# A change to a kernel

A Trainium2 kernel in Tile. Each change is traced through the code before it is run; then its result is given, and at the end why.

## The reference

~~~python
import numpy as np
def setup_inputs():
    batch, seq, hidden, n_heads = (16, 512, 768, 12)
    head_dim = hidden // n_heads
    return {'x': np.random.randn(batch, seq, hidden).astype(np.float32), 'weight': np.random.randn(hidden, hidden).astype(np.float32), 'cos': np.random.randn(seq, head_dim).astype(np.float32), 'sin': np.random.randn(seq, head_dim).astype(np.float32), 'n_heads': n_heads}
def reference(x: np.ndarray, weight: np.ndarray, cos: np.ndarray, sin: np.ndarray, n_heads: int) -> np.ndarray:
    batch, seq, hidden = x.shape
    head_dim = hidden // n_heads
    y = np.matmul(x, weight)
    y = y.reshape(batch, seq, n_heads, head_dim)
    y1, y2 = (y[..., :head_dim // 2].copy(), y[..., head_dim // 2:].copy())
    cos_exp = cos[np.newaxis, :, np.newaxis, :].copy()
    sin_exp = sin[np.newaxis, :, np.newaxis, :].copy()
    cos1, cos2 = (cos_exp[..., :head_dim // 2].copy(), cos_exp[..., head_dim // 2:].copy())
    sin1, sin2 = (sin_exp[..., :head_dim // 2].copy(), sin_exp[..., head_dim // 2:].copy())
    out1 = y1 * cos1 - y2 * sin1
    out2 = y2 * cos2 + y1 * sin2
    out = np.concatenate([out1, out2], axis=-1)
    return out.reshape(batch, seq, hidden).astype(np.float32)
import numpy as _np_drawn
_drawn = setup_inputs
def setup_inputs():
    _np_drawn.random.seed(54217700)
    return _drawn()
~~~

## The kernel

This version passes the check below.

~~~python
from contextlib import ExitStack
import numpy as np
import concourse.bass as bass
import concourse.tile as tile
from concourse import mybir
from concourse.bass import ds, ts
from concourse._compat import with_exitstack
FP32 = mybir.dt.float32
FP16 = mybir.dt.float16
MULT = mybir.AluOpType.mult
ADD = mybir.AluOpType.add
@with_exitstack
def kernel_body(
    ctx: ExitStack,
    tc: tile.TileContext,
    x: bass.AP,
    weight: bass.AP,
    cos: bass.AP,
    sin: bass.AP,
    n_heads: int,
    out: bass.AP,
):
    nc = tc.nc
    P = nc.NUM_PARTITIONS
    B, S, H = x.shape
    NH = int(n_heads)
    D = H // NH
    HD = D // 2
    NKT = H // P
    NMB = B * S // P
    SB = S // P
    NSPLIT = [(0, 512), (512, H - 512)]
    HALVES = [(0, H // 2), (H // 2, H // 2)]
    FIRST = 3
    AHEAD = 8
    xf = x.rearrange("b s h -> (b s) h")
    of = out.rearrange("b s h -> (b s) h")
    konst = ctx.enter_context(tc.tile_pool(name="konst", bufs=1))
    ident = konst.tile([P, P], FP16)
    cos_sb = konst.tile([P, SB, D], FP32)
    tee_sb = konst.tile([P, SB, D], FP32)
    w_raw = konst.tile([P, NKT, H], FP32)
    w_sb = konst.tile([P, NKT, H], FP16)
    xpool = ctx.enter_context(tc.tile_pool(name="xpool", bufs=AHEAD + 3))
    cpool = ctx.enter_context(tc.tile_pool(name="cpool", bufs=4))
    tpool = ctx.enter_context(tc.tile_pool(name="tpool", bufs=FIRST + 2))
    rpool = ctx.enter_context(tc.tile_pool(name="rpool", bufs=4))
    opool = ctx.enter_context(tc.tile_pool(name="opool", bufs=5))
    pt_pool = ctx.enter_context(tc.tile_pool(name="pt", bufs=2, space=bass.MemoryType.PSUM))
    py_pool = ctx.enter_context(tc.tile_pool(name="py", bufs=3, space=bass.MemoryType.PSUM))
    xss, x16, xTT, psys, ovs = {}, {}, {}, {}, {}
    def copy(eng, o, i_):
        if eng is nc.scalar:
            eng.copy(out=o, in_=i_)
        else:
            eng.tensor_copy(out=o, in_=i_)
    def load(i):
        xss[i] = xpool.tile([P, H], FP32, tag="xs", name="xs")
        nc.sync.dma_start(out=xss[i], in_=xf[ts(i, P), :])
    wv = weight.rearrange("(kt p) n -> p kt n", p=P)
    def load_w(kt):
        nc.sync.dma_start(out=w_raw[:, kt], in_=wv[:, kt])
    def cast_w(kt):
        nc.vector.tensor_copy(out=w_sb[:, kt], in_=w_raw[:, kt])
    def cast(i, eng):
        x16[i] = cpool.tile([P, H], FP16, tag="xc", name="xc")
        copy(eng, x16[i], xss.pop(i))
    def transpose(i, eng):
        xc = x16.pop(i)
        pt = pt_pool.tile([P, NKT, P], FP16, tag="pt", name="pt")
        for kt in range(NKT):
            nc.tensor.transpose(pt[:, kt, :], xc[:, ts(kt, P)], ident)
        xTT[i] = tpool.tile([P, NKT, P], FP16, tag="xT", name="xT")
        copy(eng, xTT[i], pt)
    def mm(i, kt, parts=NSPLIT):
        if i not in psys:
            psys[i] = py_pool.tile([P, 2, 512], FP32, tag="psy", name="psy").rearrange(
                "p b n -> p (b n)"
            )
        for noff, nsz in parts:
            nc.tensor.matmul(
                psys[i][:, ds(noff, nsz)],
                xTT[i][:, kt, :],
                w_sb[:, kt, ds(noff % H, nsz)],
                start=(kt == 0),
                stop=(kt == NKT - 1),
            )
    def rope(i, c0, n, ps, add_eng):
        sb = i % SB
        nh = n // D
        tv = rpool.tile([P, H], FP32, tag="tv", name="tv")[:, :n]
        qv = rpool.tile([P, H], FP32, tag="qv", name="qv")[:, :n]
        nc.vector.tensor_tensor(
            out=tv.rearrange("p (h d) -> p h d", d=D),
            in0=ps.rearrange("p (h d) -> p h d", d=D),
            in1=cos_sb[:, sb, :].unsqueeze(1).broadcast_to((P, nh, D)),
            op=MULT,
        )
        nc.vector.tensor_tensor(
            out=qv.rearrange("p (h t d) -> p h t d", t=2, d=HD),
            in0=ps.rearrange("p (h t d) -> p h t d", t=2, d=HD)[:, :, ::-1, :],
            in1=tee_sb[:, sb, :].rearrange("p (t d) -> p t d", t=2)
            .unsqueeze(1).broadcast_to((P, nh, 2, HD)),
            op=MULT,
        )
        ov = ovs[i]
        add_eng.tensor_tensor(out=ov[:, ds(c0, n)], in0=tv, in1=qv, op=ADD)
    def rope_whole(i):
        ovs[i] = opool.tile([P, H], FP32, tag="ov", name="ov")
        rope(i, 0, H, psys.pop(i)[:, 0:H], nc.gpsimd)
    def store(i):
        nc.scalar.dma_start(out=of[ts(i, P), :], in_=ovs.pop(i))
    id_dram = nc.inline_tensor(np.eye(P, dtype=np.float16), name="identity")
    nc.scalar.dma_start(out=ident, in_=id_dram.ap())
    load(0)
    load_w(0)
    load_w(1)
    load(1)
    load_w(2)
    nc.scalar.dma_start(out=cos_sb, in_=cos.rearrange("(sb p) d -> p sb d", p=P))
    nc.scalar.dma_start(out=tee_sb, in_=sin.rearrange("(sb p) d -> p sb d", p=P))
    load_w(3)
    load(2)
    load_w(4)
    load_w(5)
    for i in range(FIRST, AHEAD):
        load(i)
    cast(0, nc.vector)
    transpose(0, nc.vector)
    for kt in (0, 1):
        cast_w(kt)
        mm(0, kt)
    cast(1, nc.scalar)
    transpose(1, nc.scalar)
    mm(1, 0)
    mm(1, 1)
    for kt in (2, 3):
        cast_w(kt)
        mm(0, kt)
        mm(1, kt)
    cast(2, nc.scalar)
    transpose(2, nc.scalar)
    nc.vector.tensor_scalar_mul(
        out=tee_sb[:, :, 0:HD], in0=tee_sb[:, :, 0:HD], scalar1=-1.0
    )
    for kt in range(4):
        mm(2, kt)
    for kt in (4, 5):
        cast_w(kt)
        if kt == 5:
            cast(3, nc.scalar)
            transpose(3, nc.scalar)
        for i in range(FIRST):
            mm(i, kt)
            if kt == 5:
                rope_whole(i)
                xTT.pop(i)
    cast(4, nc.scalar)
    for i in range(FIRST, NMB):
        if i + AHEAD - FIRST < NMB:
            load(i + AHEAD - FIRST)
        if i + 2 < NMB:
            cast(i + 2, nc.scalar) if i + 2 > 4 else None
        if i + 1 < NMB:
            transpose(i + 1, nc.scalar)
        if i < NMB - 1:
            for kt in range(NKT):
                mm(i, kt)
            rope_whole(i)
            store(i - 3)
    i = NMB - 1
    ovs[i] = opool.tile([P, H], FP32, tag="ov", name="ov")
    for n, (c0, sz) in enumerate(HALVES):
        for kt in range(NKT):
            if i not in psys:
                psys[i] = py_pool.tile([P, 2, 512], FP32, tag="psy", name="psy")
            nc.tensor.matmul(
                psys[i][:, n, 0:sz],
                xTT[i][:, kt, :],
                w_sb[:, kt, ds(c0, sz)],
                start=(kt == 0),
                stop=(kt == NKT - 1),
            )
    for j in range(NMB - 4, NMB - 1):
        store(j)
    for n, (c0, sz) in enumerate(HALVES):
        rope(i, c0, sz, psys[i][:, n, 0:sz], nc.vector)
        nc.sync.dma_start(out=of[ts(i, P), ds(c0, sz)], in_=ovs[i][:, ds(c0, sz)])
_INS = ['x', 'weight', 'cos', 'sin', 'n_heads']
_OUTS = [((16, 512, 768), 'float32')]
_NUMBERS = {'n_heads': 12}
def kernel(**inputs):
    import numpy as _np
    import concourse.bacc as _bacc
    import concourse.tile as _tile
    from concourse import mybir as _mybir
    from concourse.bass_utils import run_bass_kernel_spmd as _run
    nc = _bacc.Bacc("TRN2", target_bir_lowering=False, num_devices=1)
    arrays, args = {}, []
    for name in _INS:
        if name in _NUMBERS:
            args.append(_NUMBERS[name])
            continue
        a = _np.ascontiguousarray(inputs[name])
        if a.dtype.kind in "iu":
            a = a.astype(_np.int64)
        arrays[f"in_{name}_dram"] = a
        args.append(nc.dram_tensor(f"in_{name}_dram", a.shape, _mybir.dt.from_np(a.dtype), kind="ExternalInput").ap())
    for i, (shape, dtype) in enumerate(_OUTS):
        dt = _mybir.dt.from_np(_np.dtype(dtype))
        args.append(nc.dram_tensor(f"out_{i}_dram", shape, dt, kind="ExternalOutput").ap())
    with _tile.TileContext(nc) as tc:
        kernel_body(tc, *args)
    r = _run(nc, [arrays], core_ids=[0])
    got = tuple(r.results[0][f"out_{i}_dram"] for i in range(len(_OUTS)))
    return got[0]
~~~

## The check

Each version is built for the chip and then run in the instruction-level simulator with its race detector on. The run must end, and the outputs must be finite and agree with the reference within bounds. A version can fail by a data race, a semaphore race, a deadlock, NaN or inf, wrong values, a read of memory that it has not written, or a refusal by the build. The simulator fills memory that was never written with NaN and refuses most reads of bytes that still belong to an earlier tile. Tile gives a tile its slot at its first write; tiles of one tag take their slots in the order in which the code first writes them, while other ready work may be reordered; a deadlock over slots is found when the kernel is built.

## Change 1, to the kernel above

~~~diff
--- before.py
+++ after.py
@@ -26,65 +26,74 @@
     NH = int(n_heads)
     D = H // NH
     HD = D // 2
-    NKT = H // P
+    R = 32
+    NQ = P // R
+    KQ = H // NQ
+    NT = KQ // (2 * R)
     NMB = B * S // P
     SB = S // P
     NSPLIT = [(0, 512), (512, H - 512)]
     HALVES = [(0, H // 2), (H // 2, H // 2)]
-    FIRST = 3
-    AHEAD = 8
-    xf = x.rearrange("b s h -> (b s) h")
     of = out.rearrange("b s h -> (b s) h")
     konst = ctx.enter_context(tc.tile_pool(name="konst", bufs=1))
-    ident = konst.tile([P, P], FP16)
     cos_sb = konst.tile([P, SB, D], FP32)
     tee_sb = konst.tile([P, SB, D], FP32)
-    w_raw = konst.tile([P, NKT, H], FP32)
-    w_sb = konst.tile([P, NKT, H], FP16)
-    xpool = ctx.enter_context(tc.tile_pool(name="xpool", bufs=AHEAD + 3))
-    cpool = ctx.enter_context(tc.tile_pool(name="cpool", bufs=4))
-    tpool = ctx.enter_context(tc.tile_pool(name="tpool", bufs=FIRST + 2))
+    w_raw = konst.tile([P, NT, 2, H], FP32)
+    w_sb = konst.tile([P, NT, 2, H], FP16)
+    xpool = ctx.enter_context(tc.tile_pool(name="xpool", bufs=3))
+    cpool = ctx.enter_context(tc.tile_pool(name="cpool", bufs=2))
+    tpool = ctx.enter_context(tc.tile_pool(name="tpool", bufs=2))
     rpool = ctx.enter_context(tc.tile_pool(name="rpool", bufs=4))
     opool = ctx.enter_context(tc.tile_pool(name="opool", bufs=5))
-    pt_pool = ctx.enter_context(tc.tile_pool(name="pt", bufs=2, space=bass.MemoryType.PSUM))
-    py_pool = ctx.enter_context(tc.tile_pool(name="py", bufs=3, space=bass.MemoryType.PSUM))
+    py_pool = ctx.enter_context(tc.tile_pool(name="py", bufs=4, space=bass.MemoryType.PSUM))
+    NJ = S // R
     xss, x16, xTT, psys, ovs = {}, {}, {}, {}, {}
-    def copy(eng, o, i_):
-        if eng is nc.scalar:
-            eng.copy(out=o, in_=i_)
-        else:
-            eng.tensor_copy(out=o, in_=i_)
-    def load(i):
-        xss[i] = xpool.tile([P, H], FP32, tag="xs", name="xs")
-        nc.sync.dma_start(out=xss[i], in_=xf[ts(i, P), :])
-    wv = weight.rearrange("(kt p) n -> p kt n", p=P)
-    def load_w(kt):
-        nc.sync.dma_start(out=w_raw[:, kt], in_=wv[:, kt])
-    def cast_w(kt):
-        nc.vector.tensor_copy(out=w_sb[:, kt], in_=w_raw[:, kt])
-    def cast(i, eng):
-        x16[i] = cpool.tile([P, H], FP16, tag="xc", name="xc")
-        copy(eng, x16[i], xss.pop(i))
-    def transpose(i, eng):
-        xc = x16.pop(i)
-        pt = pt_pool.tile([P, NKT, P], FP16, tag="pt", name="pt")
-        for kt in range(NKT):
-            nc.tensor.transpose(pt[:, kt, :], xc[:, ts(kt, P)], ident)
-        xTT[i] = tpool.tile([P, NKT, P], FP16, tag="xT", name="xT")
-        copy(eng, xTT[i], pt)
-    def mm(i, kt, parts=NSPLIT):
+    def load(b, j0=0, nj=NJ):
+        if b not in xss:
+            xss[b] = xpool.tile([P, NJ, KQ], FP32, tag="xs", name="xs")
+        for q in range(NQ):
+            nc.sync.dma_start(
+                out=xss[b][ts(q, R), j0 : j0 + nj, :],
+                in_=x[b, ds(j0 * R, nj * R), ts(q, KQ)].rearrange("(j r) k -> r j k", r=R),
+            )
+    def load_w(t):
+        for q in range(NQ):
+            nc.scalar.dma_start(
+                out=w_raw[ts(q, R), t],
+                in_=weight[ds(q * KQ + t * 2 * R, 2 * R), :].rearrange(
+                    "(r e) n -> r e n", e=2
+                ),
+            )
+    def prepare(b, g0=0, ng=SB, eng=None):
+        if b not in x16:
+            x16[b] = cpool.tile([P, SB, NT, NQ, 2 * R], FP16, tag="xc", name="xc")
+            xTT[b] = tpool.tile([P, SB, NT, NQ, 2 * R], FP16, tag="xT", name="xT")
+        for g in range(g0, g0 + ng):
+            src = xss[b][:, ts(g, NQ), :].rearrange("p j (t r) -> p t j r", t=NT)
+            if eng is nc.vector:
+                nc.vector.tensor_copy(out=x16[b][:, g], in_=src)
+            else:
+                nc.scalar.copy(out=x16[b][:, g], in_=src)
+        nc.vector.transpose(
+            out=xTT[b][:, ds(g0, ng)].bitcast(FP32).rearrange("p g t j r -> p (g t j r)"),
+            in_=x16[b][:, ds(g0, ng)].bitcast(FP32).rearrange("p g t j r -> p (g t j r)"),
+        )
+    def mm(i, t, parts=NSPLIT):
+        b, g = divmod(i, SB)
         if i not in psys:
             psys[i] = py_pool.tile([P, 2, 512], FP32, tag="psy", name="psy").rearrange(
                 "p b n -> p (b n)"
             )
-        for noff, nsz in parts:
-            nc.tensor.matmul(
-                psys[i][:, ds(noff, nsz)],
-                xTT[i][:, kt, :],
-                w_sb[:, kt, ds(noff % H, nsz)],
-                start=(kt == 0),
-                stop=(kt == NKT - 1),
-            )
+        xT = xTT[b].rearrange("p g t j (r e) -> p g t j r e", e=2)
+        for e in range(2):
+            for noff, nsz in parts:
+                nc.tensor.matmul(
+                    psys[i][:, ds(noff, nsz)],
+                    xT[:, g, t, :, :, e].rearrange("p j r -> p (j r)"),
+                    w_sb[:, t, e, ds(noff, nsz)],
+                    start=(t == 0 and e == 0),
+                    stop=(t == NT - 1 and e == 1),
+                )
     def rope(i, c0, n, ps, add_eng):
         sb = i % SB
         nh = n // D
@@ -110,81 +119,59 @@
         rope(i, 0, H, psys.pop(i)[:, 0:H], nc.gpsimd)
     def store(i):
         nc.scalar.dma_start(out=of[ts(i, P), :], in_=ovs.pop(i))
-    id_dram = nc.inline_tensor(np.eye(P, dtype=np.float16), name="identity")
-    nc.scalar.dma_start(out=ident, in_=id_dram.ap())
-    load(0)
-    load_w(0)
-    load_w(1)
-    load(1)
-    load_w(2)
+    for g in range(SB):
+        load(0, g * NQ, NQ)
+        if g < NT:
+            load_w(g)
     nc.scalar.dma_start(out=cos_sb, in_=cos.rearrange("(sb p) d -> p sb d", p=P))
     nc.scalar.dma_start(out=tee_sb, in_=sin.rearrange("(sb p) d -> p sb d", p=P))
-    load_w(3)
+    load(1)
     load(2)
-    load_w(4)
-    load_w(5)
-    for i in range(FIRST, AHEAD):
-        load(i)
-    cast(0, nc.vector)
-    transpose(0, nc.vector)
-    for kt in (0, 1):
-        cast_w(kt)
-        mm(0, kt)
-    cast(1, nc.scalar)
-    transpose(1, nc.scalar)
-    mm(1, 0)
-    mm(1, 1)
-    for kt in (2, 3):
-        cast_w(kt)
-        mm(0, kt)
-        mm(1, kt)
-    cast(2, nc.scalar)
-    transpose(2, nc.scalar)
+    for g in range(NT):
+        prepare(0, g, 1, nc.scalar)
+        for e in range(2):
+            nc.vector.tensor_copy(out=w_sb[:, g, e], in_=w_raw[:, g, e])
+        for t in range(g):
+            mm(g, t)
+        for i in range(g + 1):
+            mm(i, g)
     nc.vector.tensor_scalar_mul(
         out=tee_sb[:, :, 0:HD], in0=tee_sb[:, :, 0:HD], scalar1=-1.0
     )
-    for kt in range(4):
-        mm(2, kt)
-    for kt in (4, 5):
-        cast_w(kt)
-        if kt == 5:
-            cast(3, nc.scalar)
-            transpose(3, nc.scalar)
-        for i in range(FIRST):
-            mm(i, kt)
-            if kt == 5:
-                rope_whole(i)
-                xTT.pop(i)
-    cast(4, nc.scalar)
-    for i in range(FIRST, NMB):
-        if i + AHEAD - FIRST < NMB:
-            load(i + AHEAD - FIRST)
-        if i + 2 < NMB:
-            cast(i + 2, nc.scalar) if i + 2 > 4 else None
-        if i + 1 < NMB:
-            transpose(i + 1, nc.scalar)
-        if i < NMB - 1:
-            for kt in range(NKT):
-                mm(i, kt)
-            rope_whole(i)
-            store(i - 3)
+    prepare(0, NT, 1, nc.scalar)
+    for i in range(NT):
+        rope_whole(i)
+    for i in range(NT, NMB - 1):
+        b, g = divmod(i, SB)
+        if g == 2 and 0 < b < B - 2:
+            load(b + 2)
+        ready = i + 1 if i == NT else i + 2
+        for n in range(ready, i + 3):
+            if n < NMB:
+                prepare(*divmod(n, SB), 1)
+        for t in range(NT):
+            mm(i, t)
+        rope_whole(i)
+        store(i - 3)
     i = NMB - 1
     ovs[i] = opool.tile([P, H], FP32, tag="ov", name="ov")
+    ps = py_pool.tile([P, 2, 512], FP32, tag="psy", name="psy")
+    b, g = divmod(i, SB)
+    xT = xTT[b].rearrange("p g t j (r e) -> p g t j r e", e=2)
     for n, (c0, sz) in enumerate(HALVES):
-        for kt in range(NKT):
-            if i not in psys:
-                psys[i] = py_pool.tile([P, 2, 512], FP32, tag="psy", name="psy")
-            nc.tensor.matmul(
-                psys[i][:, n, 0:sz],
-                xTT[i][:, kt, :],
-                w_sb[:, kt, ds(c0, sz)],
-                start=(kt == 0),
-                stop=(kt == NKT - 1),
-            )
+        for t in range(NT):
+            for e in range(2):
+                nc.tensor.matmul(
+                    ps[:, n, 0:sz],
+                    xT[:, g, t, :, :, e].rearrange("p j r -> p (j r)"),
+                    w_sb[:, t, e, ds(c0, sz)],
+                    start=(t == 0 and e == 0),
+                    stop=(t == NT - 1 and e == 1),
+                )
     for j in range(NMB - 4, NMB - 1):
         store(j)
     for n, (c0, sz) in enumerate(HALVES):
-        rope(i, c0, sz, psys[i][:, n, 0:sz], nc.vector)
+        rope(i, c0, sz, ps[:, n, 0:sz], nc.vector)
         nc.sync.dma_start(out=of[ts(i, P), ds(c0, sz)], in_=ovs[i][:, ds(c0, sz)])
 _INS = ['x', 'weight', 'cos', 'sin', 'n_heads']
 _OUTS = [((16, 512, 768), 'float32')]
~~~

### Trace

1. The diff, in order.
   - Constants: `R=32`, `NQ=4`, `KQ=192`, `NT=3`, while `NKT`, `FIRST` and `AHEAD` go. `NMB=64`, `SB=4`, `NJ=16`.
   - Pools: `ident` and `pt` go. `w_raw`/`w_sb` become [128,3,2,768], `xs` has 3 slots, `xc` and `xT` 2 each, `psy` 4.
   - `load`, `load_w`: four DMAs of 32 partitions each.
   - `prepare`: a reordering cast into `x16`, then a VectorE 32x32 transpose through an FP32 view.
   - `mm`: takes `t` and loops over `e`, with a step-2 stationary operand.
   - Start-up, steady loop and last tile are rewritten.

2. Load layout. `xss[b][ts(q,R), j0:j0+nj, :]` receives `x[b, ...]` as `(j r) k -> r j k`. Partition 32q+r, slot j, column k holds x[b, 32j+r, 192q+k]. For b=0, g=2 the call is `load(0, 8, 4)`: tokens 256..383 into j=8..11, shape [32,4,192] on both sides. Four q values fill all 128 partitions. The last q reads columns 576..767, inside 768.

3. Weight layout. `ds(q*KQ + t*2*R, 2*R)` split as `(r e)` puts weight row 192q+64t+2r+e at partition 32q+r, position (t,e). The largest is 576+128+63=767. The six (t,e) planes and four q cover 768 rows once each.

4. Does the cast keep the order the transpose needs? `src` is `p t j r` of shape [128,3,4,64] with steps 64, 192, 1, which is three free dims, and `x16[b][:, g]` is [128,3,4,64]. So x16[32q+r, g, t, j, c] is x[b, 128g+32j+r, 192q+64t+c]. ScalarE and VectorE both read and write SBUF here. The counts agree.

5. Transpose. The FP32 view has last dim 32, so one g gives 3*4*32=384 columns, or 12 blocks wide. Both dimensions divide by 32. The Trainium skill's VectorE page says this path transposes 32x32 blocks independently, SBUF to SBUF. Block (q; t,j) sends word c' of partition r to word r of partition c'. A word is the fp16 pair 2c', 2c'+1, so xT[32q+c', g,t,j, 2r+e] is x[b, 128g+32j+r, 192q+64t+2c'+e].

6. Can a pair read as FP32 become NaN? That needs all eight exponent bits set, which are the upper fp16's five exponent bits and top three mantissa bits. Only an fp16 inf or NaN has those five set, and normal random inputs stay near single digits. A subnormal word arises only when the upper half is below about 2^-17; even a flush of such rare words would move an output of standard deviation near 28 by roughly one product. Neither gives a failure that the code shows.

7. Matmul contraction. `xT[:, g, t, :, :, e]` has j step 64 and r step 2; 32*2=64, so `(j r)` merges to 128 columns of step 2. Column 32j+r is token 128g+32j+r. Partition 32q+c' carries hidden index 192q+64t+2c'+e, the same index as step 3 gives for `w_sb[:, t, e]`. Contraction is paired correctly, and i=4b+g addresses rows 128i..128i+127 of `of`.

8. Accumulation flags. `start` holds at t=0, e=0 and `stop` at t=2, e=1. Parts (0,512) and (512,256) lie in separate 2 KiB banks, so one start does not clear the other's bits. Start-up order: g=0 issues mm(0,0); g=1 issues mm(1,0), mm(0,1), mm(1,1); g=2 issues mm(2,0), mm(2,1), then mm(0..2,2). Each i sees t=0,1,2 once, each group in its own tile.

9. PSUM slots. A `psy` tile is 4096 B, two banks; four slots take all 8 banks, and the `pt` pool is gone. Tiles 0, 1, 2 are open during start-up and 3 takes the fourth. Tile 4 needs slot 0, whose readers are the two VectorE multiplies of `rope_whole(0)`, issued before. The last `ps` takes the slot of tile 59. No wait points forward.

10. Are all `prepare` calls made, once each? Blocks 0,1,2 come in start-up and 3 by `prepare(0, NT, 1, ...)`. At i=3, `ready` is 4 and range(4,6) gives 4 and 5. At i=4 it gives 6, at i=6 it gives 8, at i=61 it gives 63, at i=62 only 64, skipped. Each block precedes its matmul, the last included.

11. `xs` slots. Loads 0, 1, 2 fill three. `load(3)` comes at i=6 into slot 0, whose final reader was `prepare(0,3)` before the loop. `load(4)` at i=10 takes xss[1], last read by block 7 at i=5. At i=54 (b=13) `load(15)` takes xss[12], blocks 48..51, last prepared at i=49. `0 < b < 14` gives loads 3..15, so all 16 batches arrive. The first use of xss[3] is block 12 at i=10, after its load.

12. `xc` and `xT` slots. Batch 2 first writes at i=6 (block 8), reusing batch 0. x16[0] was last read by its transpose of block 3, xT[0] by mm(3) at i=3. Batch 15 starts at i=58, reusing batch 13, whose last matmul was i=55. Nothing reads an old dictionary entry after its slot moves on.

13. Partial writes in one tile: could mm(4) read xT[1] while block 5 is being written? They use different g regions. Each g of `x16`, then `xTT`, is written whole before its reader in code, and Tile derives waits from those accesses, including VectorE to TensorE ones through the byte-identical view.

14. Output slots. `ov` has five. At i=5 tile 5 reuses ov[0], stored at i=3. The loop stores 0..59 and the tail 60..62; ov[63] reuses ov[58], already stored. Stores issued from ACT wait on earlier GpSimd adds, which depend on no later ACT copy.

15. Tail and RoPE. `ps[:, n, 0:384]` uses bank n for half n, with weights `ds(c0, 384)`; both ropes take six heads from one bank each. The negation of `tee_sb` is coded after its DMA and before any rope. SBUF total: konst 29,696, xs 36,864, xc 12,288, xT 12,288, rope 24,576, ov 15,360, together 131,072 B, far below the usable space. No removed name is still used.

16. Weighing. The riskiest new access is the step-2 read of `xTT` after a word-wise block transpose. It closes on `"(r e) n -> r e n"`, which splits weight rows into the same even and odd planes. Slots, coverage and flags also close. The remaining doubt is the builder's acceptance of the 4-byte VectorE transpose on a bitcast view, on which the Trainium skill does not say more. The forecast is a pass.

Verdict before the run: it passes the check (chance of passing: 86 in 100).

### Result

The version passed the check. It also gave the right result on a Trainium2 chip.

## Why change 1 passed

A near version read memory that it had not written, or went out of bounds:

~~~text
RuntimeError: Attempt to read data for sbuf tensor xT_196 (id: 25) accessed memory that's uninitialized
~~~

From that version to this one:

~~~diff
--- before.py
+++ after.py
@@ -144,8 +144,10 @@
     for i in range(NT, NMB - 1):
         b, g = divmod(i, SB)
-        if g == 0 and b + 2 < B:
+        if g == 2 and 0 < b < B - 2:
             load(b + 2)
-        if b + 1 < B:
-            prepare(b + 1, g, 1)
+        ready = i + 1 if i == NT else i + 2
+        for n in range(ready, i + 3):
+            if n < NMB:
+                prepare(*divmod(n, SB), 1)
         for t in range(NT):
             mm(i, t)
~~~

The easiest place to break was the hand-over from start-up to the steady loop. `prepare` must have written every block of `xTT` before `mm` reads it. Start-up prepares blocks 0 to 2, and `prepare(0, NT, 1, nc.scalar)` adds block 3, but the loop starts at `i = NT = 3`. The line `ready = i + 1 if i == NT else i + 2` makes that first trip prepare blocks 4 and 5. Each later trip prepares block i + 2, up to 63 at i = 61.

The near version instead called `prepare(b + 1, g, 1)`. At i = 3 that wrote only batch 1, g = 3. At i = 4 it wrote batch 2, g = 0. The trips i = 0, 1, 2, which would have prepared blocks 4, 5 and 6, do not exist. So `mm(4, 0)` read `xTT[1]` at g = 0, which nobody had written. The message says "sbuf tensor xT_196 ... accessed memory that's uninitialized". It names neither the batch nor the reader, so that pair is likely, derived from the code.

The deciding rule comes from the stated check and the message: every byte that a matmul reads must have been written. The later load, `g == 2 and 0 < b < B - 2`, also holds: `load(3)` at i = 6 follows block 3's cast, and block 12 is prepared at i = 10.

The trace in hindsight. The forecast was right. Step 10 decided it: it recounted the `prepare` calls across the loop's start and found blocks 4 and 5 at i = 3, then one block per trip. Steps 11 and 12 closed slot reuse with correct trips.

Step 6 has one false figure, "an output of standard deviation near 28". That is the matmul result, sqrt(768) = 27.7; the output after both rotary products is about sqrt(2 * 768) = 39.2. The argument is unaffected.

Step 16 named the even/odd pairing as the riskiest access, whereas the near version failed on block coverage; step 10 had closed that too. The result settles the open doubt there: the build accepts the VectorE transpose on the `bitcast(FP32)` view, and the values came out right in the simulator and on the chip.

To carry over. When a software-pipelined loop starts after a hand-written prologue, list every block that the prologue and the first trips produce, and check that none is left to trips the loop never makes.
